# A change to a kernel

A Trainium2 kernel in Tile. Each change is traced through the code before it is run; then its result is given, and at the end why.

## The inputs

From the reference program:

~~~python
D_MODEL = 2048
BATCH = 1
SEQ = 256
DEPTH = 2
N_A_LAYERS = DEPTH // 2
N_B_LAYERS = DEPTH - N_A_LAYERS
SSM_GROUP = 16
SSM_GROUPS = D_MODEL // SSM_GROUP
SSM_STATE = 64
SCAN_CHUNK = 128
HEAD_DIM = 128
N_HEADS = D_MODEL // HEAD_DIM
DILATION_CFG = ((128, 1), (512, 4), (2048, 16))
N_GROUPS = len(DILATION_CFG)
ATTN_BLOCK = 128
D_FF = -(-8 * D_MODEL // (3 * 256)) * 256
EPS = 1e-6
kernel_name = 'yoco_s5_dilated_window_hybrid'
_drawn_inputs = setup_inputs
def setup_inputs(seed: int = 0) -> dict:
    key = jax.random.key(seed)
    ks = jax.random.split(key, 24)
    f32 = jnp.float32
    d = D_MODEL
    qkv_w = N_HEADS * HEAD_DIM
    nrm = lambda k, shape, scale: jax.random.normal(k, shape, f32) * scale
    n_idx = jnp.arange(SSM_STATE, dtype=f32)
    x = jax.random.normal(ks[0], (BATCH, SEQ, d), f32)
    mix_norm = 1.0 + nrm(ks[1], (DEPTH, d), 0.02)
    ffn_norm = 1.0 + nrm(ks[2], (DEPTH, d), 0.02)
    ssm_a_re = -0.5 + nrm(ks[3], (N_A_LAYERS, SSM_GROUPS, SSM_STATE), 0.01)
    ssm_a_im = math.pi * n_idx + nrm(ks[4], (N_A_LAYERS, SSM_GROUPS, SSM_STATE), 0.01)
    ssm_log_dt = jax.random.uniform(ks[5], (N_A_LAYERS, SSM_GROUPS), f32, math.log(1e-3), math.log(1e-1))
    ssm_b_re = nrm(ks[6], (N_A_LAYERS, SSM_GROUPS, SSM_STATE, SSM_GROUP), SSM_GROUP ** -0.5)
    ssm_b_im = nrm(ks[7], (N_A_LAYERS, SSM_GROUPS, SSM_STATE, SSM_GROUP), SSM_GROUP ** -0.5)
    ssm_c_re = nrm(ks[8], (N_A_LAYERS, SSM_GROUPS, SSM_GROUP, SSM_STATE), SSM_STATE ** -0.5)
    ssm_c_im = nrm(ks[9], (N_A_LAYERS, SSM_GROUPS, SSM_GROUP, SSM_STATE), SSM_STATE ** -0.5)
    ssm_d = nrm(ks[10], (N_A_LAYERS, d), 1.0)
    w_glu = nrm(ks[11], (N_A_LAYERS, d, 2 * d), d ** -0.5)
    kv_norm = 1.0 + nrm(ks[12], (d,), 0.02)
    w_kv = nrm(ks[13], (d, 2 * qkv_w), d ** -0.5)
    k_norm = 1.0 + nrm(ks[14], (HEAD_DIM,), 0.02)
    w_q = nrm(ks[15], (N_B_LAYERS, d, N_GROUPS * qkv_w), d ** -0.5)
    q_norm = 1.0 + nrm(ks[16], (N_B_LAYERS, N_GROUPS, HEAD_DIM), 0.02)
    w_o = nrm(ks[17], (N_B_LAYERS, qkv_w, d), qkv_w ** -0.5)
    w_gate_up = nrm(ks[18], (DEPTH, d, 2 * D_FF), d ** -0.5)
    w_down = nrm(ks[19], (DEPTH, D_FF, d), D_FF ** -0.5)
    return {'x': x, 'mix_norm': mix_norm, 'ffn_norm': ffn_norm,
            'ssm_a_re': ssm_a_re, 'ssm_a_im': ssm_a_im, 'ssm_log_dt': ssm_log_dt,
            'ssm_b_re': ssm_b_re, 'ssm_b_im': ssm_b_im, 'ssm_c_re': ssm_c_re, 'ssm_c_im': ssm_c_im,
            'ssm_d': ssm_d, 'w_glu': w_glu, 'kv_norm': kv_norm, 'w_kv': w_kv, 'k_norm': k_norm,
            'w_q': w_q, 'q_norm': q_norm, 'w_o': w_o, 'w_gate_up': w_gate_up, 'w_down': w_down}
def setup_inputs(seed=0):
    import zlib
    import numpy as np
    out = dict(_drawn_inputs(seed))
    spreads = {}
    factors = {'mix_norm': 5.224,
     'ffn_norm': 2.847,
     'ssm_a_re': 8.0,
     'kv_norm': 6.842,
     'k_norm': 8.0,
     'q_norm': 8.0}
    for name, (base, spread) in spreads.items():
        noise = np.random.default_rng([zlib.crc32(name.encode()), seed]).standard_normal(out[name].shape)
        drawn = base * np.exp(spread * noise) if base else spread * noise
        out[name] = jnp.asarray(drawn.astype(out[name].dtype))
    for name, factor in factors.items():
        out[name] = (out[name] * factor).astype(out[name].dtype)
    return out
~~~

## The kernel

This version passes the check below. Parts that the changes do not touch are left out, as marked.

~~~python
import itertools
import math
from contextlib import ExitStack
import numpy as np
import concourse.bacc as bacc
import concourse.bass as bass
import concourse.tile as tile
from concourse import bass_utils, mybir
from concourse._compat import with_exitstack
FP32 = mybir.dt.float32
F32R = mybir.dt.float32r
I32 = mybir.dt.int32
# ... lines 13 to 15 left out
PSUM = bass.MemoryType.PSUM
P = 128
D = 2048
SEQ = 256
KT = 16
# ... lines 21 to 23 left out
HD = 128
NG = 3
GI = 16
NS = 64
EPS = 1e-6
SM_SCALE = float(HD) ** -0.5
BIG = 1e30
MAGIC = 12582912.0
LOG2E = 1.4426950408889634
LN2_HI = 0.693359375
LN2_LO = -2.12194440e-4
TWO_PI_1 = 6.28125
TWO_PI_2 = 0.0019350051879882812
TWO_PI_3 = 2.0 * math.pi - TWO_PI_1 - TWO_PI_2
# ... lines 38 to 44 stand in the diff
    def __init__(self, tc, engine):
        self.tc, self.engine = tc, engine
    def __getattr__(self, name):
        call = getattr(self.engine, name)
        return lambda *a, **k: self.tc.keep_in_program_order(call(*a, **k))
class Net:
    def __init__(self, ctx, tc, io):
        self.ctx, self.tc, self.nc, self.io = ctx, tc, tc.nc, io
        nc = self.nc
        self.const = ctx.enter_context(tc.tile_pool(name="const", bufs=1))
        self.xres = ctx.enter_context(tc.tile_pool(name="xres", bufs=2))
        self.act = ctx.enter_context(tc.tile_pool(name="act", bufs=6))
        self.ps_mm = ctx.enter_context(tc.tile_pool(name="ps_mm", bufs=4, space=PSUM))
        self.ps_tr = ctx.enter_context(tc.tile_pool(name="ps_tr", bufs=2, space=PSUM))
        self.ps_ms = ctx.enter_context(tc.tile_pool(name="ps_ms", bufs=2, space=PSUM))
        self.ident = self.const.tile([P, P], FP32, name="ident")
# ... lines 61 to 63 left out
    def alloc_x(self):
        t = [self.xres.tile([P, 4, 512], FP32, name="xr", tag="xr") for _ in range(2)]
# ... lines 66 to 74 left out
    def load_chunk(self, src):
        raw = self.wraw.tile([P, 4, 512], FP32, name="raw")
        self.nc.sync.dma_start(out=raw, in_=src)
        return raw
    def split(self, raw, half, scalar=None, vector=None):
        r = raw[:, 2 * half:2 * half + 2]
        hi = self.wsp.tile([P, 2, 512], F32R, name="whi")
        lo = self.wsp.tile([P, 2, 512], F32R, name="wlo")
        (scalar or self.nc.scalar).copy(out=hi, in_=r)
        (vector or self.nc.vector).tensor_tensor(out=lo, in0=r, in1=hi.bitcast(FP32), op=ALU.subtract)
        return [(hi[:, k], lo[:, k]) for k in range(2)]
    def warm(self, n, src, tensor):
        ps = self.ps_tr.tile([P, P], FP32, name="tr")
        for _ in range(n):
            tensor.matmul(ps, lhsT=src, rhs=src, start=True, stop=True)
    def open_block(self, n, k0=0, ps=None):
        return [ps or [self.ps_mm.tile([P, 512], FP32, name="mm") for _ in range(2)], k0, n, k0]
    def products(self, blk, ws, lhs, tensor=None):
        ps, k, n, k0 = blk
        matmul = (tensor or self.nc.tensor).matmul
        for hi, lo in ws:
            a = lhs[k]
            for th in range(2):
                ts = slice(th * P, (th + 1) * P)
                matmul(ps[th], lhsT=a[:, 0, ts], rhs=hi, start=(k == k0), stop=False)
                matmul(ps[th], lhsT=a[:, 0, ts], rhs=lo, start=False, stop=False)
                matmul(ps[th], lhsT=a[:, 1, ts], rhs=hi, start=False, stop=(k == n - 1))
# ... lines 102 to 116 left out
    def block(self, srcs, lhs):
        blk = self.open_block(4 * len(srcs))
        for src in srcs:
            self.feed(blk, src, lhs)
        return blk[0]
    def residual(self, nb, ps, dst=None):
        nc = self.nc
        for th in range(2):
            nc.vector.tensor_tensor(out=(self.x[th][nb] if dst is None else dst[th]),
                                    in0=self.x[th][nb], in1=ps[th], op=ALU.add)
# ... lines 127 to 134 left out
    def stats_end(self):
        nc = self.nc
        rs = []
        for th in range(2):
            m = self.const.tile([P, 1], FP32, name=f"m{th}", tag=f"m{th}", bufs=2)
            r = self.const.tile([P, 1], FP32, name=f"r{th}", tag=f"r{th}", bufs=2)
            nc.vector.tensor_reduce(out=m, in_=self.ss[th], axis=AX.X, op=ALU.add)
            nc.vector.tensor_scalar(out=m, in0=m, scalar1=1.0 / D, scalar2=EPS, op0=ALU.mult, op1=ALU.add)
            nc.gpsimd.tensor_tensor(out=r, in0=m, in1=self.mhalf[:, 0:1], op=ALU.pow)
            rs.append(r)
        return rs
    def xT_part(self, nb, sets):
        nc = self.nc
        for kp in range(2):
            ps = self.ps_tr.tile([P, 2, SEQ], FP32, name="tr")
            for k in range(2):
                for th in range(2):
                    c = (2 * kp + k) * P
                    nc.tensor.transpose(out=ps[:, k, th * P:(th + 1) * P], in_=self.x[th][nb][:, c:c + P],
                                        identity=self.ident)
            for k in range(2):
                kt = 4 * nb + 2 * kp + k
                for gains, lhs in sets:
                    a, g = lhs[kt], gains[:, kt:kt + 1]
                    nc.scalar.activation(out=a[:, 0], in_=ps[:, k], func=AF.Copy, scale=g)
                    nc.vector.scalar_tensor_tensor(out=a[:, 1], in0=ps[:, k], scalar=g,
                                                   in1=a[:, 0].bitcast(FP32), op0=ALU.mult, op1=ALU.subtract)
    def new_lhs(self):
        t = [self.act_tile() for _ in range(2)]
        return [t[k // 8][:, k % 8] for k in range(KT)]
    def gain_tile(self, name):
        t = self.const.tile([P, KT], FP32, name=name)
        self.nc.sync.dma_start(out=t, in_=self.io[name])
        return t
    def s5_glu(self):
        tc, nc, io = self.tc, self.nc, self.io
        carry = tc.alloc_tile_pool(name="s5carry", bufs=1)
        late = tc.alloc_tile_pool(name="s5late", bufs=1)
        early = tc.alloc_tile_pool(name="s5early", bufs=1, side="right")
# ... lines 174 to 183 stand in the diff
        gb = early.tile([P, 64, GI], FP32, name="gb")
        nc.sync.dma_start(out=gb, in_=io["gain_b"])
        for q in range(2):
            nc.sync.dma_start(out=bt[:, :, 32 * q:32 * q + 32], in_=io["b"][:, :, 32 * q:32 * q + 32])
        masks = late.tile([P, 2], FP32, name="masks")
        nc.sync.dma_start(out=masks, in_=io["masks"])
        nc.sync.dma_start(out=self.ident, in_=io["ident"])
        ct = self.xres.tile([P, 2, 64, GI], FP32, name="ct", tag="xr")
        nc.sync.dma_start(out=ct, in_=io["c"])
        ds = late.tile([P, 2, 64], FP32, name="ds")
        dmask = late.tile([P, GI], FP32, name="dmask")
        nc.sync.dma_start(out=ds, in_=io["dsk"])
        nc.sync.dma_start(out=dmask, in_=io["dmask"])
        def tl(nm, n=64, dt=FP32, tag=None):
            return early.tile([P, n], dt, name=nm, **({"tag": tag} if tag else {}))
        def ts(out, i, s1, s2, o0, o1=None):
            if o1 is None:
                V.tensor_scalar(out=out, in0=i, scalar1=s1, scalar2=None, op0=o0)
            else:
                V.tensor_scalar(out=out, in0=i, scalar1=s1, scalar2=s2, op0=o0, op1=o1)
        def stt(out, i, s, j, o0, o1):
            V.scalar_tensor_tensor(out=out, in0=i, scalar=s, in1=j, op0=o0, op1=o1)
        def tt(out, i, j, o, eng=None):
            (eng or V).tensor_tensor(out=out, in0=i, in1=j, op=o)
        def exp(out, x, nm):
            t, n, e = tl(nm + "t", tag="et"), tl(nm + "n", tag="en"), tl(nm + "e", 64, I32, "ee")
            ts(x, x, -87.0, 88.0, ALU.max, ALU.min)
            ts(t, x, LOG2E, MAGIC, ALU.mult, ALU.add)
            ts(n, t, -MAGIC, None, ALU.add)
            stt(x, n, -LN2_HI, x, ALU.mult, ALU.add)
            stt(x, n, -LN2_LO, x, ALU.mult, ALU.add)
            ts(e, n, float(2 ** 23), float(127 * 2 ** 23), ALU.mult, ALU.add)
            ts(t, x, EXP_C[7], None, ALU.mult)
            for k in range(6, 0, -1):
                stt(t, t, EXP_C[k], x, ALU.add, ALU.mult)
            stt(out, t, 1.0, e.bitcast(FP32), ALU.add, ALU.mult)
        ub = [self.act_raw([P, 16, 2, 2, NS])]
        sts = [self.act_raw([P, 2, NS, 2, 16])]
        ub.append(self.act_raw([P, 16, 2, 2, NS]))
        mt = self.act_raw([P, 4, 4, 16, GI])
        sts.append(self.act_raw([P, 2, NS, 2, 16]))
        G.memset(mt[:, :, 0:3], 0.0)
        for st in sts:
            G.memset(st[:, :, 0], 0.0)
        dsm = late.tile([P, 64, GI], FP32, name="dsm")
        def d_skip():
            tt(ds[:, 0], ds[:, 0], ds[:, 1], ALU.mult, G)
            tt(dsm, ds[:, 0].unsqueeze(2).broadcast_to([P, 64, GI]),
               dmask.unsqueeze(1).broadcast_to([P, 64, GI]), ALU.mult, G)
        ssc = early.tile([P, 2, 4], FP32, name="ssc")
        for q in range(2):
            for s in range(4):
                junk = early.tile([P, 32, GI], FP32, name="xjunk", tag="gt", bufs=3)
                A.activation(out=junk, in_=xc[:, 16 * q:16 * q + 16, :, s].rearrange("p j x i -> p (j x) i"),
                             func=AF.Square, accum_out=ssc[:, q, s:s + 1])
        ps = self.ps_ms.tile([P, 4], FP32, name="ms")
        for q in range(2):
            T.matmul(ps, lhsT=pairs, rhs=ssc[:, q], start=(q == 0), stop=(q == 1))
        rc = early.tile([P, 4], FP32, name="rc")
        self.warm(NW, pairs, T)
        A.activation(out=rc, in_=ps, func=AF.Copy, scale=1.0 / D, bias=EPS)
        G.tensor_tensor(out=rc, in0=rc, in1=self.mhalf[:, 0:4], op=ALU.pow)
# ... lines 246 to 248 left out
        V.tensor_copy(out=ldt, in_=spp[:, 2])
        exp(dt, ldt, "e1")
        ang, q, sn, cs = tl("ang"), tl("q"), tl("sn"), tl("cs")
        tt(ang, li, dt, ALU.mult)
        ts(q, ang, 1.0 / (2.0 * math.pi), MAGIC, ALU.mult, ALU.add)
        ts(q, q, -MAGIC, None, ALU.add)
        stt(ang, q, -TWO_PI_1, ang, ALU.mult, ALU.add)
        stt(ang, q, -TWO_PI_2, ang, ALU.mult, ALU.add)
        stt(ang, q, -TWO_PI_3, ang, ALU.mult, ALU.add)
        ts(ang, ang, 0.5, None, ALU.mult)
        tt(q, ang, ang, ALU.mult)
        for dst, cc in ((sn, SIN_C), (cs, COS_C)):
            ts(dst, q, cc[4], None, ALU.mult)
            for k in range(3, -1, -1):
                stt(dst, dst, cc[k], q, ALU.add, ALU.mult)
        stt(sn, sn, 1.0, ang, ALU.add, ALU.mult)
        ts(cs, cs, 1.0, None, ALU.add)
        xr = tl("xr")
# ... lines 267 to 273 stand in the diff
        tt(t2, li, li, ALU.mult)
        tt(den, den, t2, ALU.add)
        V.reciprocal(out=den, in_=den)
        tt(ca, lr, den, ALU.mult)
        tt(cb_, li, den, ALU.mult)
        t3, t4 = tl("t3"), tl("t4")
        stt(t1, sn, 2.0, cs, ALU.mult, ALU.mult)
# ... lines 281 to 328 stand in the diff
            tt(gps[qr][:, :, :, 3], bt[:, :, mo:mo + 16],
               gb[:, mo:mo + 16].unsqueeze(1).broadcast_to([P, 2, 16, GI]), ALU.mult, eng)
        def scale_x(h):
            for s in range(4):
                v = xc[:, 16 * h:16 * h + 16, :, s].rearrange("p j x i -> p (j x) i")
                A.activation(out=v, in_=v, func=AF.Copy, scale=rc[:, s:s + 1])
        def build_u(h):
            for q4 in range(4):
                ps = (self.ps_tr.tile([P, 4, 2, NS], FP32, name="tr") if q4 < 2 else
# ... lines 338 to 360 stand in the diff
            ps = self.ps_tr.tile([P, 2, 2, P], FP32, name="tr")
            for j in range(2):
                for ri in range(2):
                    T.transpose(out=ps[:, j, ri],
                                in_=g[:, ri, 4 * j2 + 2 * j:4 * j2 + 2 * j + 2].rearrange("p x s i -> p (x s i)"),
                                identity=self.ident)
            A.copy(out=gtt, in_=ps)
            return gtt
# ... lines 369 to 396 stand in the diff
            src = cp[:, :, m0:m0 + 8].rearrange("p r (j x) o -> p r j (x o)", x=2)
            for y in range(2):
                A.activation(out=cb[:, :, :, y], in_=src, func=AF.Copy, scale=masks[:, y:y + 1])
            return cb
        def build_m(qr):
            cbs = [m_operand(qr, j4) for j4 in range(2)]
            ps = self.ps_ms.tile([P, 8, 2, 2, GI], FP32, name="ms")
            for xx in range(2):
                T.matmul(ps[:, :, :, xx], lhsT=self.ident,
                         rhs=dsm[:, 16 * qr:16 * qr + 16].rearrange("p (j y) o -> p j y o", y=2),
                         start=(xx == 0), stop=False, skip_group_check=True)
            for j in range(8):
                for ri in range(2):
                    T.matmul(ps[:, j], lhsT=gps[qr][:, ri, 2 * j:2 * j + 2].rearrange("p x s i -> p (x s i)"),
                             rhs=cbs[j // 4][:, ri, j % 4].rearrange("p y c -> p (y c)"),
                             start=False, stop=(ri == 1), skip_group_check=True)
            for xx in range(2):
                r = slice(64 * xx, 64 * xx + 64)
                A.copy(out=mt[r, qr, 3].rearrange("p (j y) o -> p j y o", y=2), in_=ps[r, :, :, xx])
            for t in range(3):
                n = 16 * (t + 1)
                for xx in range(2):
                    nc.sync.dma_start(out=mt[64 * xx:64 * xx + n, qr, t],
                                      in_=mt[64 * xx + 64 - n:64 * xx + 64, qr, 3])
        def scan(qr):
            st = sts[qr // 2][:, qr % 2]
            f, pr = fsc[qr], prs[qr]
            for c in range(63):
                hh, v = st[:, c], st[:, c + 1]
                yield lambda: tt(pr, f, hh.unsqueeze(1).broadcast_to([P, 2, 2, 16]), ALU.mult, W)
                yield lambda: tt(v, v, pr[:, :, 0], ALU.add, W)
                yield lambda: tt(v, v, pr[:, :, 1], ALU.add, W)
        def run(*its):
            its = list(its)
            while its:
                for it in list(its):
                    op = next(it, None)
                    if op is None:
                        its.remove(it)
                    else:
                        op()
        def steps(n, *its):
            run(*[itertools.islice(it, 3 * n) for it in its])
        fds = {}
# ... lines 441 to 447 stand in the diff
                for y in range(2):
                    for xx in range(2):
                        T.matmul(pss[y][64 * xx:64 * xx + 64, jq],
                                 lhsT=ub[qr // 2][:, (qr % 2) * 8 + jq, y, xx],
                                 rhs=mt[:, qr, :, 2 * jq + y],
                                 start=(jq == 0), stop=False, skip_group_check=True)
            return pss
        def y_state(qr, pss, c0, c1):
            st = sts[qr // 2]
            for jq in range(8):
                for ri in range(2):
                    for xx in range(2):
                        for y in range(2):
                            r = slice(64 * y, 64 * y + 64)
                            T.matmul(pss[y][64 * xx + c0:64 * xx + c1, jq],
                                     lhsT=st[r, qr % 2, c0:c1, ri, 2 * jq + xx],
                                     rhs=fds[qr][r, :, ri, 2 * jq + xx],
                                     start=False, stop=(ri == 1), skip_group_check=True)
        def gelu(pss):
            gm = late.tile([P, 2, 4, 4, 2, GI], FP32, name="gm", tag="gm", bufs=2)
            for j4 in range(2):
                for y in range(2):
                    A.activation(out=gm[:, j4, :, :, y].rearrange("p t j o -> p j t o"),
# ... lines 471 to 533 stand in the diff
            b, c, h = slots[k]
            if h == 0:
                raws[b, c] = self.load_chunk(io["w_glu"][b, c])
            r = raws[b, c][:, 2 * h:2 * h + 2]
            hi = self.wsp.tile([P, 2, 512], F32R, name="whi")
            lo = self.wsp.tile([P, 2, 512], F32R, name="wlo")
            A.copy(out=hi, in_=r)
            ws[k] = (r, hi, lo)
        def rest(k):
            r, hi, lo = ws[k]
            tt(lo, r, hi.bitcast(FP32), ALU.subtract, W)
        gtile = {}
        def turn(qr, j4):
            if qr % 2 == 0 and j4 == 0:
                gtile[qr // 2] = self.act_tile()
                lhs.extend(gtile[qr // 2][:, k] for k in range(8))
            pt = self.ps_ms.tile([P, 4, 2, NS], FP32, name="ms")
            for t in range(4):
                T.transpose(out=pt[:, t], in_=gms[qr][:, j4, t].rearrange("p j y o -> p (j y o)"),
                            identity=self.ident)
            for xx in range(2):
                hi = lhs[4 * qr + 2 * j4 + xx][:, 0].rearrange("p (c t) -> p t c", t=4)
                A.copy(out=hi, in_=pt[:, :, xx])
            return pt
        def low(qr, j4, pt):
            for xx in range(2):
                a = lhs[4 * qr + 2 * j4 + xx]
                hi = a[:, 0].rearrange("p (c t) -> p t c", t=4)
                lo = a[:, 1].rearrange("p (c t) -> p t c", t=4)
                tt(lo, pt[:, :, xx], hi.bitcast(FP32), ALU.subtract, W)
# ... lines 564 to 566 left out
        def feed(k):
# ... lines 568 to 571 left out
            self.products(self.blk, [(hi[:, j], lo[:, j]) for j in range(2)], lhs, T)
            if s == 3 and i < last:
                if i == 0:
                    pt = self.act_raw([P, 4, 2, 512])
                    room.extend(pt[:, j] for j in range(4))
                    pt = cp.rearrange("p r m i -> p (r m i)").rearrange("p (j t n) -> p j t n", j=2, t=2)
                    room.extend(pt[:, j] for j in range(2))
                part = room[i]
                for th in range(2):
                    A.copy(out=part[:, th], in_=self.blk[0][th])
                parts[HALF1[i]] = [part[:, th] for th in range(2)]
        room = []
        high(0)
# ... lines 585 to 598 stand in the diff
            if k > 0 and k + 1 < len(slots):
                rest(k + 1)
            if k < len(slots) - 2:
                steps(BSTEPS[k % len(BSTEPS)], sq[2], sq[3])
            feed(k)
            if k == 0:
                for j4 in range(2):
                    low(1, j4, turn(1, j4))
            if k == 3:
# ... lines 608 to 613 stand in the diff
                run(sq[3])
                yl[3] = y_local(3, self.ps_mm, "mm")
                y_state(3, yl[3], 0, 64)
                gms[3] = gelu(yl[3])
            if k == len(slots) - 2:
                pts = [turn(2, j4) for j4 in range(2)]
            if k == len(slots) - 1:
                for j4 in range(2):
                    low(2, j4, pts[j4])
                for j4 in range(2):
                    low(3, j4, turn(3, j4))
        late.release()
        blk = self.blk
        with tc.tile_pool(name="glu", bufs=2, reuse_waits="tile") as work:
            gains = {n: self.gain_tile(n) for n in ("g_ffn0", "g_mix1", "g_kv", "g_ffn1")}
            self.alloc_x()
            for th in range(2):
                for nb in range(4):
                    nc.sync.dma_start(out=self.x[th][nb], in_=io["x_t"][th][:, nb * 512:(nb + 1) * 512])
            self.stats_begin()
            def whole(b):
                src = io["w_glu"][b]
                if b == HALF1[last]:
                    for c in range(2, 4):
                        self.feed(blk, src[c], lhs)
                    return blk[0]
                if b not in parts:
                    return self.block([src[c] for c in range(4)], lhs)
                half = self.open_block(KT, KT // 2)
                for c in range(2, 4):
                    self.feed(half, src[c], lhs)
                for th in range(2):
                    nc.vector.tensor_tensor(out=parts[b][th], in0=half[0][th], in1=parts[b][th], op=ALU.add)
                return parts[b]
            for nb in range(4):
                ps = whole(4 + nb)
                sg = []
                for th in range(2):
                    s = work.tile([P, 512], FP32, name="sg", bufs=4)
                    nc.scalar.activation(out=s, in_=ps[th], func=AF.Sigmoid)
                    sg.append(s)
                ps = whole(nb)
                for th in range(2):
                    nc.vector.tensor_tensor(out=sg[th], in0=ps[th], in1=sg[th], op=ALU.mult)
                    nc.vector.tensor_tensor(out=self.x[th][nb], in0=self.x[th][nb], in1=sg[th], op=ALU.add)
# ... lines 659 to 662 left out
            res = [l for _, l in nxt], self.stats_end(), gains
        carry.release()
        return res
    def ffn(self, layer, lhs, rs, nxt=None, out=None):
        nc, io = self.nc, self.io
        with self.tc.tile_pool(name=f"ffn{layer}", bufs=2, reuse_waits="tile") as work:
            rr = None
            for phase, fbs in enumerate((range(0, 6), range(6, NF))):
                hts = {}
                for f in fbs:
# ... lines 673 to 685 left out
                    for kp in range(2):
                        pt = self.ps_tr.tile([P, 2, SEQ], FP32, name="tr")
                        for k in range(2):
                            for th in range(2):
                                c = (2 * kp + k) * P
                                nc.tensor.transpose(out=pt[:, k, th * P:(th + 1) * P], in_=sg[th][:, c:c + P],
                                                    identity=self.ident)
# ... lines 693 to 716 left out
    def attention(self, kvl, ql, rs, gain):
        nc, io, tc = self.nc, self.io, self.tc
        work = tc.alloc_tile_pool(name="attn", bufs=2, reuse_waits="tile")
# ... lines 720 to 730 left out
        def head_stats(ps):
            ssq = work.tile([P, 2, 4], FP32, name="ssq")
            sc = work.tile([P, 2, 4], FP32, name="sc")
            for th in range(2):
                sq = work.tile([P, 4, HD], FP32, name="sq", bufs=1)
# ... lines 736 to 752 left out
        def heads_T(ns, hp):
            pt = self.ps_tr.tile([P, 2, SEQ], FP32, name="tr")
            for hh in range(2):
                for th in range(2):
                    nc.tensor.transpose(out=pt[:, hh, th * P:(th + 1) * P], in_=ns[th][:, 2 * hp + hh],
                                        identity=self.ident)
# ... lines 759 to 770 left out
        for nb in range(4):
            ps = self.block([io["w_kv"][4 + nb, c] for c in range(4)], kvl)
            for th in range(2):
                nc.scalar.activation(out=vv[:, th, nb * 512:(nb + 1) * 512], in_=ps[th], func=AF.Copy,
                                     scale=rs[th])
# ... lines 776 to 785 left out
        def scores(h, th):
# ... lines 787 to 792 left out
            if th == 0:
                pa = self.ps_tr.tile([P, NG, P], FP32, name="tr")
                pss = [pa[:, g] for g in range(NG)]
            else:
                pa = self.ps_ms.tile([P, 2, SEQ], FP32, name="ms")
                pb = self.ps_ms.tile([P, SEQ], FP32, name="ms")
                pss = [pa[:, 0], pa[:, 1], pb]
# ... lines 800 to 811 left out
            pr = work.tile([P, n], FP32, name=f"p{th}", bufs=2)
# ... lines 813 to 819 left out
            pt = self.ps_tr.tile([P, 3, P], FP32, name="tr")
# ... lines 821 to 827 left out
            po = self.ps_ms.tile([P, SEQ], FP32, name="ms")
# ... lines 829 to 859 left out
        for nb in range(4):
# ... lines 861 to 866 left out
            for th in range(2):
                junk = work.tile([P, 512], FP32, name="sq", tag="sq", bufs=1)
# ... lines 869 to 875 left out
def yoco_kernel(ctx: ExitStack, tc: tile.TileContext, io: dict):
    net = Net(ctx, tc, io)
# ... lines 878 to 880 left out
    net.ffn(1, l1, rs, out=io["out"])
def _chunks(w):
    k, n = w.shape
    return np.ascontiguousarray(w.reshape(k // 512, 4, P, n // 512, 512).transpose(3, 0, 2, 1, 4))
def _layouts(x, mix_norm, ffn_norm, ssm_a_re, ssm_a_im, ssm_log_dt, ssm_b_re, ssm_b_im, ssm_c_re, ssm_c_im,
# ... lines 886 to 888 left out
    def gmaj(a):
        r = a.reshape((32, 2, 2) + a.shape[1:])
        return r
    def pstate(a):
        return gmaj(a).transpose(1, 3, 0, 2).reshape(P, 64)
    ldt = np.broadcast_to(ssm_log_dt[0][:, None], (128, NS))
    sp = np.stack([pstate(ssm_a_re[0]), pstate(ssm_a_im[0]), pstate(ldt)], axis=1)
    def pb(a):
        return gmaj(a).transpose(1, 3, 0, 2, 4).reshape(P, 64, GI)
    b = np.stack([pb(ssm_b_re[0]), pb(ssm_b_im[0])], axis=1)
    cT = [ssm_c_re[0].transpose(0, 2, 1), ssm_c_im[0].transpose(0, 2, 1)]
    c = np.stack([pb(t) for t in cT], axis=1)
    pairs = np.tile(np.eye(NS, dtype=f), (2, 2))
    gm = mix_norm[0].reshape(32, 2, 2, GI)
    gain_b = np.broadcast_to(gm.transpose(1, 0, 2, 3)[:, None], (2, NS, 32, 2, GI)).reshape(P, 64, GI)
    def xrow(a):
        r = a.reshape(32, 2, 2, GI).transpose(2, 3, 0, 1).reshape(2, 1, GI, 64)
        return np.broadcast_to(r, (2, 4, GI, 64)).reshape(P, 64)
    dsk = np.stack([xrow(ssm_d[0]), xrow(mix_norm[0])], axis=1)
    dmask = np.zeros((2, 4, GI, GI), f)
    dmask[:, 3] = np.eye(GI, dtype=f)
    dmask = dmask.reshape(P, GI)
    rows = np.arange(P)
    masks = np.stack([rows < 64, rows >= 64], axis=1).astype(f)
    x2 = x.reshape(SEQ, D)
    wg = w_glu[0].reshape(8, 4, 2, 2, GI, 2 * D).transpose(0, 3, 1, 2, 4, 5).reshape(D, 2 * D)
    t = np.arange(SEQ)[:, None]
    s = np.arange(SEQ)[None, :]
    dd = t - s
    oks = [(dd >= 0) & (dd <= 128), (dd >= 0) & (dd % 4 == 0), (dd >= 0) & (dd % 16 == 0)]
    dist = np.stack([np.where(o, dd, BIG) for o in oks], axis=1).astype(f)
    def gv(v):
        return ca(v.reshape(KT, P).T)
# ... lines 922 to 928 stand in the diff
        "w_glu": _chunks(wg), "w_kv": _chunks(w_kv), "w_q": _chunks(w_q[0].reshape(D, NG, NH, HD).transpose(0, 2, 1, 3).reshape(D, NG * NH * HD)), "w_o": _chunks(w_o[0]),
        "w_gu": np.stack([_chunks(w_gate_up[i]) for i in range(2)]),
        "w_down": np.stack([_chunks(w_down[i]) for i in range(2)]),
    }
def kernel(**inputs):
    arrays = {k: np.ascontiguousarray(v) for k, v in _layouts(**{k: np.asarray(v) for k, v in inputs.items()}).items()}
    nc = bacc.Bacc("TRN2", target_bir_lowering=False, num_devices=1)
    io = {k: nc.dram_tensor(k, v.shape, FP32, kind="ExternalInput").ap() for k, v in arrays.items()}
    out = nc.dram_tensor("out", (2, P, D), FP32, kind="ExternalOutput")
    io["out"] = out.ap()
    with tile.TileContext(nc) as tc:
        yoco_kernel(tc, io)
    res = bass_utils.run_bass_kernel_spmd(nc, [arrays], core_ids=[0])
    return res.results[0]["out"].reshape(1, SEQ, D)
~~~

## The check

Each version is built for the chip and then run in the instruction-level simulator with its race detector on. The run must end, and the outputs must be finite and agree with the reference within bounds. A version can fail by a data race, a semaphore race, a deadlock, NaN or inf, wrong values, a read of memory that it has not written, or a refusal by the build. The simulator fills memory that was never written with NaN and refuses most reads of bytes that still belong to an earlier tile. Tile gives a tile its slot at its first write; tiles of one tag take their slots in the order in which the code first writes them, while other ready work may be reordered; a deadlock over slots is found when the kernel is built.

## Change 1, to the kernel above

~~~diff
--- before.py
+++ after.py
@@ -38,7 +38,8 @@
 SIN_C = [-1.66666666e-01, 8.33333133e-03, -1.98408945e-04, 2.75266386e-06, -2.39095852e-08]
 COS_C = [-4.99999995e-01, 4.16666407e-02, -1.38884035e-03, 2.47618853e-05, -2.60770891e-07]
 EXP_C = [1.0 / math.factorial(k) for k in range(8)]
-NW = 14
+NW = 8
+LEAD = 5
 HALF1 = (0, 5, 1, 6, 2, 7, 4)
 BSTEPS = (2, 2, 3)
 class InOrder:
@@ -174,10 +175,10 @@
         V = nc.vector
         T, A, G, W = (InOrder(tc, e) for e in (nc.tensor, nc.scalar, nc.gpsimd, nc.vector))
         xc = self.act_raw([P, 32, 2, 4, GI])
-        for q in range(2):
-            A.dma_start(out=xc[:, 16 * q:16 * q + 16], in_=io["x_c"][:, 16 * q:16 * q + 16])
         spp = early.tile([P, 3, 64], FP32, name="spp")
         nc.sync.dma_start(out=spp, in_=io["sp"])
+        for q in range(2):
+            nc.sync.dma_start(out=xc[:, 16 * q:16 * q + 16], in_=io["x_c"][:, 16 * q:16 * q + 16])
         pairs = early.tile([P, P], FP32, name="pairs")
         nc.sync.dma_start(out=pairs, in_=io["pairs"])
         bt = early.tile([P, 2, 64, GI], FP32, name="bt")
@@ -267,7 +268,8 @@
         ts(lr, spp[:, 0], -1e-4, None, ALU.min)
         tt(xr, lr, dt, ALU.mult)
         exp(mag, xr, "e2")
-        lam = early.tile([P, 2, 64], FP32, name="lam")
+        pz = late.tile([P, 4, 3, 64], FP32, name="pz")
+        lam = pz[:, 0, 1:3]
         t1, t2 = tl("t1"), tl("t2")
         den, ca, cb_ = tl("den"), tl("ca"), tl("cb_")
         tt(den, lr, lr, ALU.mult)
@@ -281,48 +283,44 @@
         tt(lam[:, 1], t1, mag, ALU.mult)
         stt(t3, sn, -2.0, sn, ALU.mult, ALU.mult)
         stt(lam[:, 0], t3, 1.0, mag, ALU.add, ALU.mult)
-        tb0 = self.ps_mm.tile([P, 2, 2, 2, 64], FP32, name="mm")
-        gpa = self.ps_mm.tile([P, 2, 16, GI], FP32, name="mm")
-        tb2 = self.ps_mm.tile([P, 512], FP32, name="mm")
-        tb3 = self.ps_mm.tile([P, 2, 2, 64], FP32, name="mm")
-        half = lambda t, m: t.rearrange("p (k r m) -> p k r m", k=2, r=2)
-        tabs = [tb0[:, 0], tb0[:, 1], half(tb2[:, 0:256], 64), tb3]
-        prs = [half(tb2[:, 256 + 64 * k:320 + 64 * k], 16) for k in range(4)]
-        fsc = [tb3[:, :, :, 16 * k:16 * k + 16] for k in range(4)]
-        gpb = early.tile([P, 2, 16, GI], FP32, name="gpb")
+        ts(pz[:, 0, 0], pz[:, 0, 2], -1.0, None, ALU.mult)
+        tab = self.ps_mm.tile([P, 2, 3, 64], FP32, name="mm")
+        ga = [self.ps_mm.tile([P, 512], FP32, name="mm")]
+        bp, bq = [self.ps_mm.tile([P, 512], FP32, name="mm") for _ in range(2)]
+        ga.append(bq)
+        ga = [t.rearrange("p (k m i) -> p k m i", k=2, i=GI) for t in ga]
+        gpb = [early.tile([P, 2, 16, GI], FP32, name=f"gpb{k}") for k in range(2)]
         gqt = late.tile([P, 2, 2, 16, GI], FP32, name="gq", tag="gm", bufs=2)
-        gq = [gqt[:, k] for k in range(2)]
-        pf = late.tile([P, 4, 2, 2, 64], FP32, name="pf")
-        def form(t, z):
-            f = tabs[t]
-            W.tensor_copy(out=f[:, 0, 0], in_=z[:, 0])
-            W.tensor_copy(out=f[:, 1, 1], in_=z[:, 0])
-            W.tensor_copy(out=f[:, 1, 0], in_=z[:, 1])
-            W.tensor_scalar(out=f[:, 0, 1], in0=z[:, 1], scalar1=-1.0, scalar2=None, op0=ALU.mult)
-        def keep(t0, t1):
-            for t in range(t0, t1):
-                A.copy(out=pf[:, t].rearrange("p k r m -> p r k m"), in_=tabs[t])
-        form(0, lam)
-        pw = [lam]
-        def power():
-            k = len(pw)
-            z = early.tile([P, 2, 64], FP32, name=f"pw{k}")
+        tab3 = bp[:, 256:448].rearrange("p (z m) -> p z m", z=3)
+        tabs = [tab[:, 0], tab[:, 1], tab3]
+        cut = lambda t, a: t[:, a:a + 128].rearrange("p (q k r m) -> p q k r m", q=2, k=2, r=2)
+        fp, prq, fq, prp = cut(bp, 0), cut(bq, 0), cut(bq, 128), cut(bp, 128)
+        fsc = [fp[:, 0], fq[:, 0], fp[:, 1], fq[:, 1]]
+        prs = [prq[:, 0], prp[:, 0], prq[:, 1], prp[:, 1]]
+        def power(t):
             pr = early.tile([P, 2, 2, 64], FP32, name="pr")
-            tt(pr, tabs[0], pw[-1].unsqueeze(1).broadcast_to([P, 2, 2, 64]), ALU.mult, W)
-            tt(z, pr[:, :, 0], pr[:, :, 1], ALU.add, W)
-            pw.append(z)
-            form(k, z)
-        cf = late.tile([P, 2, 2, 64], FP32, name="cform")
+            for r in range(2):
+                tt(pr[:, r], pz[:, 0, 1 - r:3 - r], pz[:, t - 1, 1 + r].unsqueeze(1).broadcast_to([P, 2, 64]), ALU.mult)
+            tt(pz[:, t, 1:3], pr[:, 0], pr[:, 1], ALU.add)
+            ts(pz[:, t, 0], pz[:, t, 2], -1.0, None, ALU.mult)
+        def table(out, par, eng):
+            src = pz[:, 3].rearrange("p z (q e m) -> p z q e m", q=2, e=2)
+            for r in range(2):
+                o, i = out[:, :, :, r].rearrange("p q k m -> p k q m"), src[:, 1 - r:3 - r, :, par]
+                if eng is A:
+                    A.copy(out=o, in_=i)
+                else:
+                    eng.tensor_copy(out=o, in_=i)
+        cf = late.tile([P, 3, 64], FP32, name="cform")
         def coefs():
             ni = lam[:, 1]
             stt(t1, lam[:, 0], -1.0, ca, ALU.add, ALU.mult)
             tt(t2, ni, cb_, ALU.mult)
             stt(t3, lam[:, 0], -1.0, cb_, ALU.add, ALU.mult)
             tt(t4, ni, ca, ALU.mult)
-            tt(cf[:, 0, 0], t1, t2, ALU.add)
-            tt(cf[:, 0, 1], t3, t4, ALU.subtract)
-            ts(cf[:, 1, 1], cf[:, 0, 0], -1.0, None, ALU.mult)
-            V.tensor_copy(out=cf[:, 1, 0], in_=cf[:, 0, 1])
+            tt(cf[:, 0], t1, t2, ALU.add)
+            tt(cf[:, 1], t3, t4, ALU.subtract)
+            ts(cf[:, 2], cf[:, 0], -1.0, None, ALU.mult)
         gps = [early.tile([P, 2, 16, 4, GI], FP32, name=f"gp{qr}") for qr in range(4)]
         def gain(qr, eng):
             mo = 16 * qr
@@ -338,23 +336,36 @@
                       self.ps_ms.tile([P, 4, 2, NS], FP32, name="ms"))
                 for j in range(4):
                     for y in range(2):
-                        src = xc[64 * h:64 * h + 64, 2 * (4 * q4 + j) + y].rearrange("p x s i -> p (x s i)")
+                        src = xc[64 * y:64 * y + 64, 16 * h + 4 * q4 + j].rearrange("p x s i -> p (x s i)")
                         T.transpose(out=ps[:, j, y], in_=src,
-                                    identity=self.ident[64 * h:64 * h + 64, 64 * h:64 * h + 64])
+                                    identity=self.ident[64 * y:64 * y + 64, 64 * y:64 * y + 64])
                 for xx in range(2):
                     A.activation(out=ub[h][:, 4 * q4:4 * q4 + 4, :, xx], in_=ps, func=AF.Copy,
                                  scale=masks[:, xx:xx + 1])
-        def taps(qr, eng=None):
+        def taps(qr, two=True):
             mo = 16 * qr
             g = gps[qr]
-            pa, pb = gq if eng else (gpa, gpb)
+            def mul(s, r):
+                pr = (ga, gpb)[r][s % 2 if two else 0]
+                tt(pr, tabs[2 - s][:, 1 - r:3 - r, mo:mo + 16].unsqueeze(3).broadcast_to([P, 2, 16, GI]),
+                   g[:, r, :, 3].unsqueeze(1).broadcast_to([P, 2, 16, GI]), ALU.mult, W)
+            def add(s):
+                b = s % 2 if two else 0
+                tt(g[:, :, :, s], ga[b], gpb[b], ALU.add, W)
+            seq = "m20 m21 m10 a2 m11 m00 a1 m01 a0" if two else "m20 m21 a2 m10 m11 a1 m00 m01 a0"
+            for w in seq.split():
+                if w[0] == "m":
+                    yield lambda: mul(int(w[1]), int(w[2]))
+                else:
+                    yield lambda: add(int(w[1]))
+        def taps_g(qr):
+            mo = 16 * qr
+            g = gps[qr]
             for s in range(2, -1, -1):
-                for r, pr in enumerate((pa, pb)):
-                    f = pf[:, 2 - s, r, :, mo:mo + 16] if eng else tabs[2 - s][:, :, r, mo:mo + 16]
-                    yield lambda f=f, r=r, pr=pr: tt(
-                        pr, f.unsqueeze(3).broadcast_to([P, 2, 16, GI]),
-                        g[:, r, :, 3].unsqueeze(1).broadcast_to([P, 2, 16, GI]), ALU.mult, eng or W)
-                yield lambda s=s: tt(g[:, :, :, s], pa, pb, ALU.add, eng or W)
+                for r in range(2):
+                    tt(gqt[:, r], pz[:, 2 - s, 1 - r:3 - r, mo:mo + 16].unsqueeze(3).broadcast_to([P, 2, 16, GI]),
+                       g[:, r, :, 3].unsqueeze(1).broadcast_to([P, 2, 16, GI]), ALU.mult, G)
+                tt(g[:, :, :, s], gqt[:, 0], gqt[:, 1], ALU.add, G)
         def taps_T(i):
             g, j2 = gps[i // 4], i % 4
             gtt = early.tile([P, 2, 2, P], FP32, name="gt", tag="gt", bufs=3)
@@ -369,28 +380,25 @@
         def inject(i, gtt):
             qr, j2 = divmod(i, 4)
             st = sts[qr // 2][:, qr % 2]
-            ps = self.ps_ms.tile([P, 2, 2, 2, NS], FP32, name="ms")
+            ps = self.ps_ms.tile([P, 2, 4, NS], FP32, name="ms")
             for j in range(2):
                 ju = (qr % 2) * 8 + 2 * j2 + j
                 for ri in range(2):
                     for y in range(2):
-                        T.matmul(ps[64 * y:64 * y + 64, j, ri],
+                        T.matmul(ps[64 * y:64 * y + 64, ri, 2 * j:2 * j + 2],
                                  lhsT=gtt[:, j, ri, 64 * y:64 * y + 64],
                                  rhs=ub[qr // 2][:, ju, y].rearrange("p x c -> p (x c)"),
                                  start=True, stop=True)
-            for j in range(2):
-                m0 = 4 * j2 + 2 * j
-                A.copy(out=st[:, 1:64, :, m0:m0 + 2].rearrange("p c r m -> p r m c"),
-                       in_=ps[:, j, :, :, 0:63])
+            A.copy(out=st[:, 1:64, :, 4 * j2:4 * j2 + 4].rearrange("p c r m -> p r m c"), in_=ps[:, :, :, 0:63])
         cp = carry.tile([P, 2, 64, GI], FP32, name="cp")
         def pair(out, f, src):
             pr = late.tile([P, 2, 2, 16, GI], FP32, name="fpr")
             for k in range(2):
-                tt(pr[:, k], f[:, k].unsqueeze(3).broadcast_to([P, 2, 16, GI]), src, ALU.mult, G)
+                tt(pr[:, k], f[k].unsqueeze(3).broadcast_to([P, 2, 16, GI]), src, ALU.mult, G)
             tt(out, pr[:, :, 0], pr[:, :, 1], ALU.add, G)
         def build_c(qr):
             mo = 16 * qr
-            pair(cp[:, :, mo:mo + 16], cf[:, :, :, mo:mo + 16], ct[:, :, mo:mo + 16])
+            pair(cp[:, :, mo:mo + 16], [cf[:, k:k + 2, mo:mo + 16] for k in range(2)], ct[:, :, mo:mo + 16])
         def m_operand(qr, j4):
             m0 = 16 * qr + 8 * j4
             cb = early.tile([P, 2, 4, 2, 32], FP32, name="cb", tag="cb", bufs=2)
@@ -441,7 +449,7 @@
         def powers(qr):
             mo = 16 * qr
             for t in range(4):
-                pair(fds[qr][:, t], pf[:, t, :, :, mo:mo + 16], cp[:, :, mo:mo + 16])
+                pair(fds[qr][:, t], [pz[:, t, 1 - k:3 - k, mo:mo + 16] for k in range(2)], cp[:, :, mo:mo + 16])
         def y_local(qr, pool, nm):
             pss = [pool.tile([P, 8, 4, GI], FP32, name=nm) for _ in range(2)]
             for jq in range(8):
@@ -471,63 +479,66 @@
                                  in_=pss[y][:, 4 * j4:4 * j4 + 4], func=AF.Gelu_apprx_tanh)
             return gm
         coefs()
-        power()
-        power()
+        for t in range(1, 4):
+            power(t)
         gain(0, W)
-        for qr in (1, 3, 2):
+        A.copy(out=tab, in_=pz[:, 0:2])
+        A.copy(out=tab3, in_=pz[:, 2])
+        scale_x(0)
+        build_u(0)
+        table(fp, 0, A)
+        build_c(0)
+        for qr in (1, 2, 3):
             gain(qr, G)
         run(taps(0))
-        for h in range(2):
-            scale_x(h)
-        build_u(0)
-        keep(0, 3)
-        build_c(0)
+        run(taps(1))
+        d_skip()
+        taps_g(3)
         build_c(1)
-        run(taps(3, G))
-        d_skip()
-        run(taps(1))
-        power()
+        sq = [scan(qr) for qr in range(4)]
         gtt = taps_T(0)
         for i in range(4):
             g0, gtt = gtt, taps_T(i + 1)
             inject(i, g0)
-            if i == 0:
-                keep(3, 4)
-        fds = {qr: self.xres.tile([P, 4, 2, 16, GI], FP32, name="fdx", tag="xr") for qr in range(1)}
-        powers(0)
-        build_c(2)
-        build_c(3)
-        fds[1] = self.xres.tile([P, 4, 2, 16, GI], FP32, name="fdx", tag="xr")
-        powers(1)
-        sq = [scan(qr) for qr in range(4)]
-        run(itertools.islice(sq[0], 9), taps(2))
+        table(fq, 1, W)
+        third = taps(2, False)
+        run(itertools.islice(third, 4))
+        run(itertools.islice(sq[0], 3 * LEAD + 1), third)
         for i in range(4, 7):
             g0, gtt = gtt, taps_T(i + 1)
             inject(i, g0)
         inject(7, gtt)
+        scale_x(1)
+        build_m(0)
         build_u(1)
         gtt = taps_T(8)
         for i in range(8, 16):
             g0, gtt = gtt, taps_T(i + 1) if i < 15 else None
             inject(i, g0)
         fd = self.act_raw([P, 2, 4, 2, 16, GI])
+        fds = {0: self.xres.tile([P, 4, 2, 16, GI], FP32, name="fdx", tag="xr")}
+        powers(0)
+        build_c(2)
+        build_c(3)
+        fds[1] = self.xres.tile([P, 4, 2, 16, GI], FP32, name="fdx", tag="xr")
+        powers(1)
         for qr in (2, 3):
             fds[qr] = fd[:, qr - 2]
             powers(qr)
-        build_m(0)
         build_m(1)
-        steps(32, sq[0], sq[1])
         yl = {0: y_local(0, self.ps_tr, "tr")}
         build_m(2)
         yl[1] = y_local(1, self.ps_mm, "mm")
         build_m(3)
         warm = late.tile([P, 1], FP32, name="warm")
         A.activation(out=warm, in_=masks[:, 0:1], func=AF.Gelu_apprx_tanh)
+        steps(32, sq[0], sq[1])
         for qr in range(2):
             y_state(qr, yl[qr], 0, 32)
         early.release()
         self.open_weights()
-        steps(28, sq[0], sq[1])
+        steps(62 - 32 - LEAD, sq[0], sq[1])
+        run(itertools.islice(sq[0], 2), itertools.islice(sq[1], 3))
         slots = [(b, c, h) for b in HALF1 for c in range(2) for h in range(2)]
         raws, ws, lhs = {}, {}, []
         def high(k):
@@ -585,14 +596,16 @@
         high(1)
         y_state(0, yl[0], 32, 64)
         gms[0] = gelu(yl[0])
-        steps(3, sq[1], sq[2])
+        pts = [turn(0, j4) for j4 in range(2)]
+        run(itertools.islice(sq[1], 1))
+        run(sq[1], itertools.islice(sq[2], 3 * LEAD))
         rest(0)
         y_state(1, yl[1], 32, 64)
-        pts = [turn(0, j4) for j4 in range(2)]
         gms[1] = gelu(yl[1])
         rest(1)
         for j4 in range(2):
             low(0, j4, pts[j4])
+        run(itertools.islice(sq[2], 1))
         for k in range(len(slots)):
             if k + 2 < len(slots):
                 high(k + 2)
@@ -608,6 +621,8 @@
                 yl[2] = y_local(2, self.ps_ms, "ms")
             if k == 17:
                 y_state(2, yl[2], 0, 32)
+            if k == len(slots) - 3:
+                run(sq[2], itertools.islice(sq[3], 3))
             if k == len(slots) - 3:
                 y_state(2, yl[2], 32, 64)
                 gms[2] = gelu(yl[2])
@@ -922,7 +937,7 @@
     return {
         "ident": np.eye(P, dtype=f),
         "sp": sp, "b": b, "c": c, "pairs": pairs, "gain_b": gain_b, "dsk": dsk, "dmask": dmask, "masks": masks,
-        "x_c": x2.reshape(NS, 4, 2, 32, 32).reshape(NS, 4, 2, 32, 2, GI).transpose(2, 0, 3, 4, 1, 5).reshape(P, 32, 2, 4, GI), "x_t": x2.reshape(2, P, D),
+        "x_c": x2.reshape(NS, 4, 2, 16, 2, 2, GI).transpose(4, 0, 2, 3, 5, 1, 6).reshape(P, 32, 2, 4, GI), "x_t": x2.reshape(2, P, D),
         "g_ffn0": gv(ffn_norm[0]), "g_ffn1": gv(ffn_norm[1]), "g_mix1": gv(mix_norm[1]), "g_kv": gv(kv_norm),
         "headg": np.concatenate([q_norm[0], k_norm[None]], axis=0).T,
         "dist0": dist[:P, :, :P], "dist1": dist[P:],
~~~

### Trace

1. The hunks in order.
- `NW` 14→8; new `LEAD = 5`.
- The `xc` loads move from `A` to `nc.sync`.
- `lam` becomes a view of the new `pz` [P,4,3,64].
- `ps_mm` tiles are now `tab`, `ga[0]`, `bp`, `bq`. `power` and `table` work from `pz`. `cf` shrinks to [P,3,64].
- `build_u`: source partitions `64*y`, identity block by `y`. `taps` is rewritten; `taps_g` is new.
- `inject`: `ps` [P,2,4,NS], one copy. `pair` takes a list.
- `powers` reads `pz`.
- The schedule and scan counts are reordered.
- An extra `run(sq[2], ...)` at k = 25.
- New host layout of `x_c`.

2. Is `pz` read before it is written? Each row holds (−im, re, im). `lam[:,1]` and `lam[:,0]` write `pz[:,0,2]` and `pz[:,0,1]`, then `ts(pz[:,0,0], ...)` writes slot 0. In `power(1)`, r=0 gives (re, im)·re' and r=1 gives (−im, re)·im'. Their sum is the complex product. Rows 1, 2, 3 are written whole before `A.copy(out=tab...)` and `table`. `powers` uses k=0 (re, im) and k=1 (−im, re), equal to the old `pf[t,k,r]` after the `r k` swap. `cf` = (c0, c1, −c0) sliced `k:k+2` gives (c0,c1), (c1,−c0), which reproduces the old four entries.

3. PSUM regions and operands. Four tiles take the four "mm" slots. `bp`: `fp` 0:128, `prp` 128:256, `tab3` 256:448. `bq`: `prq` 0:128, `fq` 128:256, and `ga[1]` covers all 512 columns.
Does `ga[1]` overwrite `fq`? `taps(0)` and `taps(1)` write `ga[1]` on `W`. `table(fq, 1, W)` follows on the same in-order queue. `taps(2, False)` picks index 0 only, so `fq` survives. `prq` is written by scan 0 after those taps as well.
In the scan, qr 0 reads `fp` (in `bp`) and writes `prq`; qr 1 reads `fq` and writes `prp`. `table` maps m = q·32 + e·16 + m', so qr = 2q + e, and `fsc` = [fp0, fq0, fp1, fq1] fits.
Each Vector op has one PSUM input: `mul` reads `tabs`, `add` reads `ga` plus SBUF `gpb`, and the scan reads `f` or `pr`. `taps_g` and `pair` on `G` touch SBUF only.

4. The `taps` lambdas close over `w`. `run` calls `op()` straight after `next`, so `w` is current. The order m20 m21 m10 a2 m11 m00 a1 m01 a0 uses buffer 0 for s=2 and s=0, and buffer 1 for s=1. `m00` rewrites `ga[0]` after `a2` has read it.

5. Layout of `x_c`. Old: partition half = h, column 2j+y. New: axes (c,s,h,j,y,x,i) transposed to partition (y,c), column 16h+j. `build_u` reads `xc[64y.., 16h+4q4+j]`, which is the same group 64h+4(4q4+j)+2y+x. `scale_x(h)` covers columns 16h..16h+16 on all partitions and is issued before `build_u(h)` in both cases. `pairs` sums both halves and both q, so `rc` still covers the whole row.

6. `build_u` transposes into `ps`. The tile [P,4,2,NS] fp32 is 512 words, one 2 KiB bank. The output `ps[:, j, y]` spans 128 partitions, all four quadrants.
Old code: one h per tile, so all eight transposes read partitions 64h..64h+64 and used one row tile.
New code, first trips (q4=0): j=0, y=0 reads `xc[0:64]` with `ident[0:64, 0:64]`, row tile 0, and writes columns 0:64. Next, j=0, y=1 reads `xc[64:128]` with `ident[64:128, 64:128]`, row tile 64, and writes columns 64:128 of the same bank. The alternation continues through j=3 and repeats for q4=1..3 and both h.
Does anything order these writes? Their bytes are disjoint, and Tile adds no wait between these two TensorE transposes into one tile. `keep_in_program_order` names issue order on one queue. The Trainium skill, "TensorE: Matmul & The Clock Gate", states that the row position follows the operands' start partition and that matmuls on distinct row groups run concurrently, a few ns apart. The Trainium skill, "PSUM — Partial Sum Buffer", states that different row tiles may not access one bank at the same time, that software must synchronise them, and that two such writes into one bank × quadrant raised the collision error.
The kernel's other two-row-tile site shows the closing form: `y_state` reads `st[r,...]` with r = 64y and writes `pss[y]`, a separate tile per row tile. `build_u` now has no such split and no wait between the transposes. This is a PSUM bank conflict, met at the second transpose of `build_u(0)`.

7. `inject`. `lhsT` spans all 128 partitions, and the outputs differ by column tile `64*y`, in different quadrants. The output `ps[.., ri, 2j:2j+2]` is 128 contiguous words. The copy maps (r, m, c) onto `st[:,1:64,:,4j2:4j2+4]`, with m = 2j+x as before.

8. Scan counts, 189 ops each. sq0: 16 + 96 + 75 (`steps(25)`) + 2 = 189. sq1: 96 + 75 + 3 = 174, then 1, then the rest. `y_state(…,0,32)` needs 31 steps: sq0 has 112 ops and sq1 has 96, both above 93.
sq2: 15 + 1 = 16 before the loop. `len(slots)` = 28, and `steps` runs for k=0..25. By k=17 it has added 42 steps, 142 ops in all, above 93. The total is 8·7+4 = 60 steps, so 196 ≥ 189 and sq2 is done before k=25's `y_state`. sq3 gets 180+3, and `run(sq[3])` ends it. Scan 0 starts after injects 0–3, and scan 1 after inject 7.

9. Slots. "xr" (2): `ct` and `fds[0]`, then `fds[1]` after `build_c(3)`, the last reader of `ct`, on `G`. `build_m(0)` needs `d_skip` and `build_c(0)`, both earlier. `yl[1]` needs two "mm" slots: `tab` and `ga[0]` free after `taps(2)`. "gm": `gqt` is released after `taps_g(3)`. `turn(0)` moves ahead, taking both "ms" slots until `low(0)`, with no "ms" use between. `late` shrinks, since `pz` is 3 KiB against 4 KiB for `pf`. `early` gains a 2 KiB `gpb` and drops `lam` and the `pw` tiles. The SBUF total cannot be formed from the printed lines.

10. Weighing. Values, counts and slots close. The one open fault is step 6: back-to-back TensorE writes from row tiles 0 and 64 into one PSUM bank with nothing but issue order between them, present on every schedule and early in the run. The forecast is a bank conflict reported as a data race. A refusal at build for the same pair is the second possibility.

Verdict before the run: it fails with a data race (chance of passing: 17 in 100).

### Result

The version failed with a data race.

~~~text
PsumBankConflict: PSUM bank conflict (core 0): PE WRITE(tr_274) and the earlier PE WRITE(tr_274) both use PSUM bank 5, partitions 0-31, and nothing orders them: the earlier instruction is PE instruction #11 and engine PE is only synchronized with PE instructions through #2. PSUM collision: two Tensor Engine matmuls from different row tiles (stationary operands at SBUF partitions 0 and 64, tiling mode 64x128) write the same PSUM bank quadrant (partitions 0-127 and 0-127) without ordering. The PE array runs different row tiles of one tiling mode concurrently; on trn2 this is NRT error 1004 (PSUM_COLLISION) at 4 or more fp32 columns per matmul and silently wrong sums at 1-2 columns.
Prior Instruction I-275 :  PE Matmult wait:S[Activation_49]>=15 out=[dt.float32@tr_274_set:[[512, 128], [1, 64]]] in=[dt.float32@ident_73_set:[[128, 64], [1, 64]], dt.float32@actr_85_set:[[4096, 64], [1, 128]]] start_tensor_calc=True stop_tensor_calc=True is_transpose=True tile_size=(64, 128) tile_position=(0, 0) 
Current Instruction I-276 :  PE Matmult out=[dt.float32@tr_274_set+64:[[512, 128], [1, 64]]] in=[dt.float32@ident_73_set+8256:[[128, 64], [1, 64]], dt.float32@actr_85_set+262144:[[4096, 64], [1, 128]]] start_tensor_calc=True stop_tensor_calc=True is_transpose=True tile_size=(64, 128) tile_position=(64, 0) 
~~~

## Trying a fix

Step 6 found this fault: I-275 and I-276 are its first two transposes of `build_u(0)`, at stationary partitions 0 and 64, meeting in bank 5 through tile tr_274. Each `y` must get its own PSUM tile; the four existing tiles suffice, eight `j` apiece.

~~~diff
--- before.py
+++ after.py
@@ -333,13 +333,13 @@
         def build_u(h):
             for q4 in range(4):
-                ps = (self.ps_tr.tile([P, 4, 2, NS], FP32, name="tr") if q4 < 2 else
-                      self.ps_ms.tile([P, 4, 2, NS], FP32, name="ms"))
-                for j in range(4):
-                    for y in range(2):
-                        src = xc[64 * y:64 * y + 64, 16 * h + 4 * q4 + j].rearrange("p x s i -> p (x s i)")
-                        T.transpose(out=ps[:, j, y], in_=src,
-                                    identity=self.ident[64 * y:64 * y + 64, 64 * y:64 * y + 64])
+                e, y = divmod(q4, 2)
+                ps = (self.ps_tr.tile([P, 8, NS], FP32, name="tr") if q4 < 2 else
+                      self.ps_ms.tile([P, 8, NS], FP32, name="ms"))
+                for j in range(8):
+                    src = xc[64 * y:64 * y + 64, 16 * h + 8 * e + j].rearrange("p x s i -> p (x s i)")
+                    T.transpose(out=ps[:, j], in_=src,
+                                identity=self.ident[64 * y:64 * y + 64, 64 * y:64 * y + 64])
                 for xx in range(2):
-                    A.activation(out=ub[h][:, 4 * q4:4 * q4 + 4, :, xx], in_=ps, func=AF.Copy,
+                    A.activation(out=ub[h][:, 8 * e:8 * e + 8, y, xx], in_=ps, func=AF.Copy,
                                  scale=masks[:, xx:xx + 1])
         def taps(qr, two=True):
~~~

Each tile is now written from one row tile, and two live tiles never share a bank. Its 8 × 64 fp32 values still fill one bank, and the four tiles together cover all 16 `j` and both `y`. Reuse of a `warm` slot at row tile 64 follows a different tiling mode, as `y_state` already does after `y_local`. A second fault hidden behind the stopped run, in the new schedule, remains the main risk. Chance of passing: 83 in 100.

The patched version passed the check.

The patched version passed the check and was not run on a chip. Giving each row tile its own bank cures the fault; all eight tiles and the half-split layout of `xc` stay, and only the alternation of row tiles within one PSUM tile goes. "Each `y` must get its own PSUM tile" is too strong: a wait between the row tiles would also order the writes.

## Why change 1 failed

The deciding rule is in the message and in the Trainium skill, "PSUM — Partial Sum Buffer": different row tiles may not access one bank at once, and software must synchronise them. Before the change the slices were `64 * h`, so all transposes into one tile shared a row tile.

A chip would meet the fault too: each transpose writes 64 fp32 columns, above the 4 at which error 1004 was measured (not run on a chip).

The trace in hindsight. Step 6 decided it: it named both row tiles, the shared bank and the second transpose of `build_u(0)`.

Step 6 took `keep_in_program_order` to mean issue order from its name alone; the message confirms that nothing orders the pair. Step 10's second possibility, a refusal at build, did not occur. Step 9's unformed SBUF total is settled for the build, since the version ran. The patched version differs from the failing one only in `build_u`, and its pass shows that nothing else in the change fails the check.

To carry over. When a change alters the start partition of a transpose's or matmul's operands, check whether TensorE writes from different row tiles of one tiling mode land in one PSUM bank and quadrant with no wait between them. Disjoint columns and queue order do not keep them apart there.
